# A change to a kernel

A Trainium2 kernel in raw Bass. Each change is traced through the code before it is run; then its result is given, and at the end why.

## The inputs

From the reference program:

~~~python
D_MODEL = 1024
BATCH = 1
SEQ = 256
DEPTH = 1
DA_HEADS = 8
DA_HEAD_DIM = 64
DA_V_DIM = 2 * DA_HEAD_DIM
DA_QK_W = DA_HEADS * 2 * DA_HEAD_DIM
DA_V_W = DA_HEADS * DA_V_DIM
Q_BLOCK = 128
DIL_PAIRS = ((128, 1), (512, 4), (2048, 16))
DIL_HEADS_PER_GROUP = 4
DIL_HEADS = DIL_HEADS_PER_GROUP * len(DIL_PAIRS)
DIL_HEAD_DIM = 64
DIL_W = DIL_HEADS * DIL_HEAD_DIM
DIL_OUT_W = DIL_HEADS_PER_GROUP * DIL_HEAD_DIM
N_BRANCH = 2
IN_COLS = 2 * DA_QK_W + DA_V_W + 3 * DIL_W + N_BRANCH * D_MODEL
ROPE_THETA = 500000.0
ROT_DIM = 16
D_FF = 2816
EPS = 1e-6
NEG = -1e30
N_META = 16
D_HY = 512
HY_GROUPS = 8
HY_SHORT = 3
HY_EMB = 33
HY_BANDS = (HY_EMB - 1) // 2
HY_FFN = 64
HY_TARGET = 1e-2
HY_DECAY_HI = 0.3
HY_DECAY_LO = 1.5
D_RG = 1024
RG_HEADS = 8
RG_HEAD_DIM = D_RG // RG_HEADS
RG_CONV = 4
RG_C = 8.0
PEER_HEADS = 8
N_KEYS = 128
N_EXPERTS = N_KEYS * N_KEYS
D_KEY = 256
D_HALF = D_KEY // 2
PEER_TOPK = 16
PEER_CHUNK = 16
D_IN = 3 * D_HY + 2 * D_RG + 2 * D_MODEL
def setup_inputs(seed=0):
    out = dict(first_inputs(seed))
    for name, value in second_inputs(seed + 1).items():
        if name != "x":
            out[name + "_2"] = value
    return out
def setup_inputs(seed=0):
    import zlib
    import numpy as np
    out = dict(_drawn_inputs(seed))
    spreads = {}
    factors = {'g_final_2': 8.287,
     'g_mix_2': 2.815,
     'b_gate_2': 7.675,
     'hy_conv_b_2': 2.895,
     'hy_b1_2': 2.889,
     'hy_freq_2': 8.0,
     'rg_gate_b_2': 27.47,
     'g_ffn_2': 30.728,
     'rg_conv_b_2': 6.03}
    for name, (base, spread) in spreads.items():
        noise = np.random.default_rng([zlib.crc32(name.encode()), seed]).standard_normal(out[name].shape)
        drawn = base * np.exp(spread * noise) if base else spread * noise
        out[name] = __import__('jax').numpy.asarray(drawn.astype(out[name].dtype))
    for name, factor in factors.items():
        out[name] = (out[name] * factor).astype(out[name].dtype)
    return out
~~~

## The kernel

This version passes the check below. Parts that the changes do not touch are left out, as marked.

~~~python
import math
from contextlib import ExitStack
import numpy as np
import concourse.bass as bass
from concourse import mybir
F32 = mybir.dt.float32
F32R = mybir.dt.float32r
I32 = mybir.dt.int32
U32 = mybir.dt.uint32
BF16 = mybir.dt.bfloat16
ALU = mybir.AluOpType
ACT = mybir.ActivationFunctionType
AX = mybir.AxisListType
P = 128
D = 1024
KT = D // P
T = 256
NM = 16
L = T + NM
FF = 2816
FT = FF // P
EPS = 1e-6
DA_H = 8
DH = 64
DIL = ((1, 64), (4, 64), (16, 64))
DIL_H = 4
# ... lines 27 to 31 left out
HYT = HY // P
HB = 16
FW = 64
RT = D // P
# ... lines 36 to 43 left out
NS = 6
NW = 3
EARLY = 4
CW = 1024
# ... lines 48 to 54 left out
START, N_CHUNKS = {}, 0
for _name, _n in STAGES:
    START[_name] = N_CHUNKS
    N_CHUNKS += _n
def _split_plan():
    by, hi, lo, before, slot = [], [], [], [], []
# ... lines 61 to 112 left out
def build(nc, x_d, meta_d, pos_d, stream_d, cols_d, w1_d, w2_d, w3_d, zt_d, decay_d, dft_d, idft_d, mask_d, sq_d, keys_d, out_d):
    with ExitStack() as ctx:
# ... lines 115 to 120 left out
        def sem(name):
            return ctx.enter_context(nc.semaphore(name))
# ... lines 123 to 125 left out
        sq = sb("sq", [P, KT, L])
        cols = sb("cols", [P, N_COLS])
        square = sb("square", [P, 3, P])
        ident, swap, ones = square[:, 0, :], square[:, 1, :], square[:, 2, :]
        stat = sb("stat", [P, 2, 32])
        rstd_out = sb("rstd_out", [P, L])
        root_t, rstd_t = stat[:, 0, 0:3], stat[:, 1, 0:3]
        sub_root_t, sub_rstd_t = stat[:, 0, 16:32], stat[:, 1, 16:32]
        small = sb("small", [P, 256])
# ... lines 135 to 140 left out
        ring_lo = over("ring_lo", "ring", 0, [P, NS, CW])
# ... lines 142 to 150 left out
        ps = ctx.enter_context(nc.psum_tensor("ps", [P, 8, 512], F32))
# ... lines 152 to 164 left out
        def col(name, n=0):
            at = COL[name] + n
            return cols[:, at:at + 1]
# ... lines 168 to 202 left out
        raw, rot = s.take(2, T), s.take(2, T)
        qk = s.take(28, T)
        va, vd = s.take(2, D), s.take(2, 3 * DIL_H * DH)
# ... lines 206 to 216 left out
        ffn_act = ffn_part[:, 0, :, :], ffn_part[:, 1, :, :]
        squared = arena[:, 7424:7424 + KT * T].rearrange("p (a b) -> p a b", a=KT)
        warm = arena[:, 3328:3328 + T]
        eps_half, eps_full, spare = small[:, 240:241], small[:, 241:242], small[:, 242:243]
# ... lines 221 to 260 left out
        assert s.at <= TOP_AT + 42 * NK
        gates_all = arena[:, :].rearrange("p (e t) -> p e t", t=T)
# ... lines 263 to 268 stand in the diff
        lo_pool, lo_dve = sem("lo_pool"), sem("lo_dve")
        h_hi, h_lo = sem("h_hi"), sem("h_lo")
# ... lines 271 to 273 left out
        loaded_cols, loaded_square, loaded_pos = sem("loaded_cols"), sem("loaded_square"), sem("loaded_pos")
# ... lines 275 to 278 left out
        sq_ready, sq_added = sem("sq_ready"), sem("sq_added")
        ssq_ready, std_ready = sem("ssq_ready"), sem("std_ready")
        rstd_ready, rstd_spread = sem("rstd_ready"), sem("rstd_spread")
# ... lines 282 to 287 stand in the diff
        flt_pe, flt_arg, flt_sin, flt_k = sem("flt_pe"), sem("flt_arg"), sem("flt_sin"), sem("flt_k")
        lam_prod, lam_sum, lam_exp = sem("lam_prod"), sem("lam_sum"), sem("lam_exp")
# ... lines 290 to 292 left out
        qk_ready = sem("qk_ready")
        va_copied, vd_copied, gate_copied = sem("va_copied"), sem("vd_copied"), sem("gate_copied")
# ... lines 295 to 315 left out
        tok_summed, tok_std, tok_rstd = sem("tok_summed"), sem("tok_std"), sem("tok_rstd")
# ... lines 317 to 319 left out
        def acc(n):
            return ps[:, n // 2, (n % 2) * T:(n % 2 + 1) * T]
# ... lines 322 to 327 left out
        def real(buf, k):
            return buf[:, k, NM:L]
        def ffn_up(base, j):
            return base + (1 if j == 0 else 3 * j)
        def ffn_down(base, j):
            return base + (3 * FT - 1 if j == FT - 1 else 3 * j + 4)
        def hi_part(c):
            if c >= START["experts"]:
                return peer_hi[:, SLOT[c], :]
            if SLOT[c] >= 2 * NW:
# ... lines 338 to 348 stand in the diff
            return ps[:, (1, 3)[n] if n < 2 else 4 + n % 2, :]
        def squares_at(n):
            return squared if n in (0, 2, 4) else sq
# ... lines 352 to 366 left out
            return sum(1 for n in range(N_EARLY, e) if joins(n))
        def joins(e):
# ... lines 369 to 374 stand in the diff
            return ps[:, 4 + 2 * t + b, j * P:(j + 1) * P]
        def quad_bank(q):
# ... lines 377 to 379 left out
        def _(sp):
            def part(n):
# ... lines 382 to 384 left out
            part(0)
            part(1)
# ... lines 387 to 391 left out
            sp.dma_start(square[:], sq_d).then_inc(loaded_square, 16)
# ... lines 393 to 409 left out
        def _(pool):
# ... lines 411 to 443 left out
            pool.wait_ge(x_ready, 8 * 4)
# ... lines 445 to 459 left out
        def _(act_e):
# ... lines 461 to 466 left out
            act_e.dma_start(cols[:], cols_d).then_inc(loaded_cols, 16)
# ... lines 468 to 474 stand in the diff
            def sqrt_table():
                A(spare, eps_full, ACT.Sqrt)
            def gained(n, name, half):
                for k in range(KT):
                    if k == 2:
                        root(n, T, half)
                    A(h[:, k, 0:T], acc(k), ACT.Copy, scale=col(name, k)).then_inc(gy_ready, 1)
# ... lines 482 to 496 stand in the diff
                    act_e.wait_ge(chunk_done, later(BEFORE[c] + 1, i, step))
                A(hi_part(c), ring[:, c % NS, :], ACT.Copy).then_inc(hi_ready, 1)
            todo = [0]
            def hi_to(c):
                for n in range(todo[0], c + 1):
                    if BY[n]:
                        hi(n)
                todo[0] = c + 1
            def input_hi(ready, w=T):
                for k in range(KT):
                    act_e.wait_ge(h_ready, ready + k + 1)
                    A(h_parts[0][:, k, L - w:L], h[:, k, L - w:L], ACT.Copy).then_inc(h_hi, 1)
# ... lines 509 to 511 left out
            for k in range(KT):
                if k % 2 == 0:
                    act_e.wait_ge(loaded_part[k // 2], 16)
                A(h_parts[0][:, k, NM:L], real(x, k), ACT.Copy, scale=col("g_pre_ffn1", k)).then_inc(h_hi, 1)
# ... lines 516 to 526 left out
            def ffn(f, base):
# ... lines 528 to 561 left out
                with act_e.Fori(0, (FT - plain) // 2) as i:
                    for m in (plain, plain + 1):
                        turn(m, i, 2)
                todo[0] = base + 3 * FT + 2
            ffn(0, START["ffn1"])
# ... lines 567 to 584 stand in the diff
                hi_to(START["qk"] + n + 5)
                between(n)
            hi_to(START["vd"] + 4)
            act_e.wait_ge(chunk_done, START["vd"])
            act_e.wait_ge(r_kept, 2)
# ... lines 590 to 595 stand in the diff
                    act_e.wait_ge(da_mixed, 2 * (hd - 1))
                for c in range(2):
                    for q in range(2):
                        A(da_p[:, hd % 2, 2 * c + q, :], ps[:, 2 * (hd % 2) + c, q * T:(q + 1) * T], ACT.Exp,
                          bias=small[:, 64 + 8 * (hd % 2) + 2 * c + q:65 + 8 * (hd % 2) + 2 * c + q], scale=DH ** -0.5,
                          accum_out=small[:, 80 + 8 * (hd % 2) + 2 * c + q:81 + 8 * (hd % 2) + 2 * c + q]).then_inc(da_exp, 1)
            da_exps(0)
            for hd in range(DA_H):
                if hd + 1 < DA_H:
                    da_exps(hd + 1)
                hi_to(START["gates"] + hd + 3)
# ... lines 607 to 609 left out
                A(da_at[:, hd % 2, :], ps[:, 6, :], ACT.Copy).then_inc(da_tcopied, 1)
            def dl_exps(j):
                act_e.wait_ge(dl_nbias, j + 1)
                o = 98 + 10 * (j % 2)
                for q in range(2):
                    A(dl_p[j % 2][:, :, q, :], dl_p[j % 2][:, :, q, :], ACT.Exp, bias=small[:, o + 2 + q:o + 3 + q], scale=DH ** -0.5,
                      accum_out=small[:, o + 6 + q:o + 7 + q]).then_inc(dl_exp, 1)
# ... lines 617 to 639 left out
            for hd in range(DA_H):
                act_e.wait_ge(oa_ready, hd + 1)
                A(oa_parts[:, 0, hd, :], oa[:, hd, :], ACT.Copy).then_inc(oa_hi, 1)
# ... lines 643 to 647 left out
            for n in range(KT):
                hi_to(START["proj_a"] + n + 3)
                act_e.wait_ge(merged_ready, n + 1)
                A(merged_parts[:, 0, n, :], mix_bank(n), ACT.Copy).then_inc(merged_hi, 1)
            for b in range(KT // 2):
                hi_to(START["out1"] + 2 * b + 4)
                if b == KT // 2 - 1:
                    hi_to(START["ffn2"] + 3)
                    sqrt_table()
                act_e.wait_ge(chunk_done, START["out1"] + 2 * b + 2)
                squared_in(3, 2 * b, acc(2 * b))
                squared_in(3, 2 * b + 1, acc(2 * b + 1))
            gained(3, "g_post_mix", False)
            for k in range(KT):
                act_e.wait_ge(x_ready, KT + k + 1)
                scaled_hi(4, k, "g_pre_ffn2")
            hi_to(START["ffn2"] + 4)
            root(4, T)
# ... lines 666 to 679 stand in the diff
            for n in range(RT):
                if n < EARLY:
                    act_e.wait_ge(early_scaled, n + 1)
                else:
                    act_e.wait_ge(chunk_done, START["rgx"] + n + 1)
                for d in range(2):
                    A(xc[d][:, n, :], in2_bank(n)[:, 0 if d == 0 else NM:L], ACT.Identity, scale=col("rg_conv_w_2", 4 * d * RT + n), bias=col("rg_conv_b_2", d * RT + n)).then_inc(rg_tap, 1)
                hi_to(START["rgx"] + n + 5)
            for n in range(12):
                part = (2, 1, 0)[n // 4] * HYT + n % 4
                act_e.wait_ge(chunk_done, START["hyena"] + n + 1)
                A(hu[:, n, :], in2_bank(RT + n)[:, 0:L], ACT.Identity, scale=col("hy_conv_w_2", 12 + part), bias=col("hy_conv_b_2", part)).then_inc(hy_tap, 1)
                hi_to(min(START["hyena"] + n + 5, START["rggate"] - 1))
            for d in range(2):
                for g in range(2):
                    for t in range(RT):
# ... lines 696 to 701 left out
                        A(r_g[d][:, t, :] if g == 0 else gate, gate, ACT.Sigmoid, bias=col("rg_gate_b_2", n)).then_inc(rg_sig, 1)
# ... lines 703 to 810 left out
            def expert(done, buf):
                act_e.wait_ge(chunk_done, done)
                A(ge_p[:, buf, :], ps[:, 4 + buf, 0:T], ACT.Gelu_apprx_tanh).then_inc(gelu_ready, 1)
            def tokens_out(t):
                act_e.wait_ge(xt_turned, t + 1)
                for b in range(2):
                    A(x_tok[:, t, b * 512:(b + 1) * 512], ps[:, 6 + b, :], ACT.Copy).then_inc(xt_ready, 1)
# ... lines 818 to 830 left out
            def out_of(t):
                for j in range(4):
                    if j == 0:
                        act_e.wait_ge(tok_turned, 2 * t + 1)
# ... lines 835 to 849 stand in the diff
        @block.vector
        def _(dve):
            steps = [0]
            V = nc.vector
            def link(ins):
                steps[0] += 1
# ... lines 856 to 873 stand in the diff
                for k in range(1, KT):
                    add_square(n, k, w)
                    after(k)
# ... lines 877 to 880 left out
            def norm_in(n, name, src, dst, w):
# ... lines 882 to 884 left out
                for k in range(KT):
                    V.scalar_tensor_tensor(dst(k), src(k), col(name, k), rstd(w), ALU.mult, ALU.mult).then_inc(h_ready, 1)
            def residual(n):
# ... lines 888 to 899 stand in the diff
            def scaled_lo(use, k, name):
                dve.wait_ge(h_hi, use * KT + k + 1)
                V.scalar_tensor_tensor(h_parts[1][:, k, NM:L], real(x, k), col(name, k), h_parts[0][:, k, NM:L].bitcast(F32), ALU.mult, ALU.subtract).then_inc(h_lo, 1)
# ... lines 903 to 910 left out
            def input_lo(use, w=T):
                for k in range(KT):
                    dve.wait_ge(h_hi, use * KT + k + 1)
                    V.tensor_tensor(h_parts[1][:, k, L - w:L], h[:, k, L - w:L], h_parts[0][:, k, L - w:L].bitcast(F32), ALU.subtract).then_inc(h_lo, 1)
            def lo(c, i=0, his=0, los=0):
                dve.wait_ge(hi_ready, later(HI[c], i, his))
                V.tensor_tensor(ring_lo[:, c % NS, :], ring[:, c % NS, :], hi_part(c).bitcast(F32), ALU.subtract).then_inc(lo_dve, 1)
# ... lines 918 to 950 left out
            def ffn(f, base):
                def one(n, done, buf):
# ... lines 953 to 961 left out
                    V.tensor_tensor(ffn_act[1][:, buf, :], up, ffn_act[0][:, buf, :].bitcast(F32), ALU.subtract).then_inc(act_ready, 1)
# ... lines 963 to 968 left out
                if f == 0:
                    for n in (1, 2):
                        V.tensor_tensor(small[:, n - 1:n], col(f"lambda_q{n}"), col(f"lambda_k{n}"), ALU.mult).then_inc(lam_prod, 1)
                    V.scalar_tensor_tensor(small[:, 32:48], lam, -1.0, lam, ALU.mult, ALU.max).then_inc(lam_e, 1)
# ... lines 973 to 982 left out
                with dve.Fori(0, (FT - plain) // 2) as i:
# ... lines 984 to 991 stand in the diff
            keep_rstd(2)
# ... lines 993 to 995 left out
            def between(n):
# ... lines 997 to 1013 left out
                if n == 25:
                    dve.wait_ge(lam_exp, 2)
# ... lines 1016 to 1029 left out
                    V.tensor_scalar(small[:, 160:176], pl, RG_C, None, ALU.mult).then_inc(sp_ready, 1)
                    V.tensor_scalar(small[:, 176:192], pl, -RG_C, None, ALU.mult).then_inc(sp_ready, 1)
            for n in range(28):
                dve.wait_ge(chunk_done, START["qk"] + n + 1)
                straight = qk_bank(n)[:, 0:T]
                link(V.stream_shuffle(ps[:, 6 + n % 2, 0:T], straight, HALVES))
                link(V.tensor_tensor(straight, straight, rope_c, ALU.mult))
                link(V.tensor_tensor(rot[:, n % 2, :], ps[:, 6 + n % 2, 0:T], rope_s, ALU.mult))
# ... lines 1038 to 1047 stand in the diff
            def da_max(hd):
                dve.wait_ge(da_scores, hd + 1)
                o = 8 * (hd % 2)
                link(V.tensor_reduce(small[:, 48 + o:52 + o], ps[:, 2 * (hd % 2):2 * (hd % 2) + 2, :].rearrange("p c (q k) -> p c q k", q=2), AX.X, ALU.max, negate=True))
                V.tensor_scalar(small[:, 64 + o:68 + o], small[:, 48 + o:52 + o], DH ** -0.5, None, ALU.mult).then_inc(da_nbias, 1)
            def da_mix(hd):
                dve.wait_ge(da_exp, 4 * (hd + 1))
                o = 80 + 8 * (hd % 2)
                link(V.reciprocal(small[:, o:o + 4], small[:, o:o + 4]))
                link(V.tensor_scalar(small[:, o + 2:o + 4], small[:, o + 2:o + 4], small[:, 7:8], None, ALU.mult))
                if hd >= 2:
                    dve.wait_ge(da_turned, hd - 1)
                for q in range(2):
                    link(V.tensor_scalar(da_t[:, q, :], da_p[:, hd % 2, 2 + q, :], small[:, o + 2 + q:o + 3 + q], None, ALU.mult))
                    V.scalar_tensor_tensor(da_a[:, hd % 2, q, :], da_p[:, hd % 2, q, :], small[:, o + q:o + q + 1], da_t[:, q, :], ALU.mult, ALU.add).then_inc(da_mixed, 1)
# ... lines 1063 to 1127 left out
            for n in range(KT):
                link(V.tensor_tensor(merged[:, n, :], acc(n), sg[:, 8 + n, :], ALU.mult))
# ... lines 1130 to 1136 left out
            add_squares(3)
            residual(3)
            add_squares(4, lambda k: scaled_lo(2, k - 3, "g_pre_ffn2") if k >= 3 else None)
            for k in range(KT - 3, KT):
                scaled_lo(2, k, "g_pre_ffn2")
# ... lines 1142 to 1149 stand in the diff
                    inverse(6, L)
                early_low(0, k, early_rgx, x[:, k, :], NORMS[6])
            norm_in(6, NORMS[6], lambda k: x[:, k, :], lambda k: h[:, k, :], L)
            def scale_early(n):
                dve.wait_ge(chunk_done, START["rgx"] + n + 1)
# ... lines 1155 to 1158 left out
            for n in range(RT):
# ... lines 1160 to 1162 left out
                src = in2_bank(n)
                for j in range(1, 4):
                    if j > 1:
                        dve.wait_ge(dve_step, steps[0] - 1)
                    V.scalar_tensor_tensor(xc[0][:, n, j:L], src[:, 0:L - j], col("rg_conv_w_2", j * RT + n), xc[0][:, n, j:L], ALU.mult, ALU.add).then_inc(dve_step, 1)
# ... lines 1168 to 1176 left out
            for n in range(12):
                dve.wait_ge(hy_tap, n + 1)
                src = in2_bank(RT + n)
                part = (2, 1, 0)[n // 4] * HYT + n % 4
# ... lines 1181 to 1434 left out
            def expert(tile, n, buf, part):
                dve.wait_ge(gelu_ready, n)
                V.tensor_tensor(act_p[:, buf, :], ge_p[:, buf, :], tile, ALU.mult).then_inc(act_gated, 1)
                dve.wait_ge(act_gated, n + (2 * FT - NA))
                V.tensor_copy(peer_part[0][:, part, :], act_p[:, buf, :]).then_inc(act_hi, 1)
                dve.wait_ge(act_hi, n + 2 * FT)
                V.tensor_tensor(peer_part[1][:, part, :], act_p[:, buf, :], peer_part[0][:, part, :].bitcast(F32), ALU.subtract).then_inc(peer_act, 1)
# ... lines 1442 to 1450 left out
                    expert(gates_all[:, bass.ds(i * 6 + (NA + m), 1), :].rearrange("p a t -> p (a t)"), i * 6 + (NA + m + 1), m % 2, m % 3)
            lo(base + 2 * NK - 1)
# ... lines 1453 to 1468 stand in the diff
            def out_of(t):
                dve.wait_ge(tok_turned, 2 * t + 2)
                for j in range(4):
                    V.tensor_scalar(h[:, 4 + j, NM + t * P:NM + (t + 1) * P], turned_back(t, 1, j), col(NORMS[8], 4 + j), None, ALU.mult).then_inc(out_dve, 1)
# ... lines 1473 to 1479 left out
        def _(pe):
            M = nc.tensor.matmul
            def land(c):
                pe.wait_ge(landed[c % NS], 16 * (c // NS + 1))
# ... lines 1484 to 1490 left out
            def product(out, c, cols_at, parts, start, stop):
                w_hi, w_lo = hi_part(c)[:, cols_at:cols_at + P], ring_lo[:, c % NS, cols_at:cols_at + P]
                M(out, w_hi, parts[0], start=start, stop=False, skip_group_check=True)
                M(out, w_hi, parts[1], start=False, stop=False, skip_group_check=True)
                return M(out, w_lo, parts[0], start=False, stop=stop, skip_group_check=True)
            def tile(c, out, parts, ready=None, beside=None):
                low(c)
                for k in range(KT):
                    if ready:
                        pe.wait_ge(ready[0], ready[1] + k + 1)
                    ins = product(out, c, k * P, parts(k), k == 0, k == KT - 1)
# ... lines 1502 to 1506 left out
            def h_real(k):
# ... lines 1508 to 1510 left out
            def spread(out, column, tn):
# ... lines 1512 to 1524 stand in the diff
            def warm_up(n):
                for _ in range(n):
                    M(ps[:, 6, T:T + P], ident, ident, start=True, stop=True)
            def opening(first, outs, begins, parts, hi_sem, lo_sem, seen, n=None, late=(0, 0, 0, 0), w=T, sum_at=None, spread_at=None):
                for step in range(KT + max(late)):
                    if step < KT:
                        pe.wait_ge(hi_sem, seen + step + 1)
                    for m, out in enumerate(outs):
                        c, k = first + m, step - late[m]
                        if not 0 <= k < KT:
                            continue
                        if k == 0:
                            low(c)
                        M(out, hi_part(c)[:, k * P:(k + 1) * P], parts(k)[0], start=(k == 0 and begins[m]), stop=False, skip_group_check=True)
                        M(out, ring_lo[:, c % NS, k * P:(k + 1) * P], parts(k)[0], start=False, stop=False, skip_group_check=True)
                    if step == sum_at:
                        sum_of(n, w)
                    if step == spread_at:
                        spread_rstd(n, w)
                if n is not None and sum_at is None:
                    sum_of(n, w)
                for pair in range(0, len(outs), 2):
                    for k in range(KT):
                        pe.wait_ge(lo_sem, seen + k + 1)
                        for m in (pair, pair + 1):
                            ins = M(outs[m], hi_part(first + m)[:, k * P:(k + 1) * P], parts(k)[1], start=False, stop=(k == KT - 1), skip_group_check=True)
                            if k == KT - 1:
                                ins.then_inc(chunk_done, 1)
                    if n is not None and pair == 0 and spread_at is None:
                        spread_rstd(n, w)
# ... lines 1555 to 1557 left out
            def ffn(f, base):
                def half(j, buf, part, i=0, step=0, beside=None):
                    c = ffn_up(base, j) - 1 + part
                    low(c, i, step)
                    for k in range(KT):
                        if j == 0 and part == 0:
                            pe.wait_ge(h_lo, k + 1)
# ... lines 1565 to 1568 left out
                def norm_beside(k):
                    if k == 1:
                        pe.wait_ge(loaded_square, 16)
                        sum_of(0)
                    if k == 6:
                        spread_rstd(0)
                def first(j, buf, i=0, step=0):
                    half(j, buf, 0, i, step)
                    half(j, buf, 1, i, step)
# ... lines 1578 to 1590 stand in the diff
                    pe.wait_ge(act_ready, i * 2 + (f * FT + m) if step else f * FT + m)
                    second(m - 1, (m - 1) % 2, False, False, i, step)
# ... lines 1593 to 1597 left out
                else:
                    opening(base, [ps[:, 4 + m // 2, m % 2 * T:(m % 2 + 1) * T] for m in range(4)], (True, False, True, False), h_real, h_hi, h_lo, 2 * KT, 4)
                pe.wait_ge(act_ready, f * FT + 1)
                second(0, 0, True, False)
                plain = 2
                if f == 0:
# ... lines 1604 to 1607 left out
                    M(ps[0:FW, 7, 0:L], w1[0:2 * HB + 1, :], zt[0:2 * HB + 1, :], start=True, stop=True).then_inc(flt_pe, 1)
# ... lines 1609 to 1611 left out
                    M(ps[0:FW, 7, 0:L], w2[0:FW, :], hdn[0:FW, :], start=True, stop=True).then_inc(flt_pe, 1)
# ... lines 1613 to 1615 left out
                with pe.Fori(0, (FT - plain) // 2) as i:
                    for m in (plain, plain + 1):
# ... lines 1618 to 1626 stand in the diff
                    pe.wait_ge(qk_ready, 6)
                if n in (8, 11, 14):
# ... lines 1629 to 1634 left out
                    for d in range(2):
                        ins = M(ps[0:tn, 1 + d, :], hdn[0:FW + 1, t0:t0 + tn], w3[0:FW + 1, d * HY:(d + 1) * HY], start=True, stop=True)
                    ins.then_inc(flt_pe, 1)
                if n in (17, 20, 23):
                    m = (n - 17) // 3
                    f0, fn = LT[m]
                    pe.wait_ge(flt_k, 6 + 2 * m)
                    for d, src in ((0, ksum), (1, kdif)):
# ... lines 1643 to 1657 stand in the diff
                    turned = m + 1
            pe.wait_ge(flt_k, 12)
            pe.wait_ge(qk_ready, 26)
            for name, width, b0 in (("va", D, 0), ("vd", 3 * DIL_H * DH, 4)):
                if b0:
                    pe.wait_ge(qk_ready, 28)
# ... lines 1664 to 1685 left out
                ins = tile(START["gates"] + n, gate_bank(n), h_real, None, beside)
# ... lines 1687 to 1789 left out
            opening(START["out1"], [acc(0), acc(1)], (True, False), merged_of, merged_hi, merged_lo, 0)
            for n in range(2, KT):
                tile(START["out1"] + n, acc(n), merged_of).then_inc(chunk_done, 1)
            sum_of(3)
# ... lines 1794 to 1801 stand in the diff
                if n >= 6:
                    pe.wait_ge(rg_conv, n - 5)
                tile(START["rgx"] + n, in2_bank(n)[:, 0:L], h_all, (h_lo, 3 * KT) if n == EARLY else None).then_inc(chunk_done, 1)
# ... lines 1805 to 1810 left out
            for d in range(2):
                w = L if d == 0 else T
                for g in range(2):
                    c = START["rggate"] + 2 * d + g
                    land(c)
                    for t in range(RT):
# ... lines 1817 to 1823 left out
                        M(side_bank(n)[:, 0:w], ring[:, c % NS, t * P:(t + 1) * P], xc[d][:, t, :], start=True, stop=True).then_inc(rg_gated if t < RT - 1 else chunk_done, 1)
# ... lines 1825 to 1913 left out
            def second(e, begin=False, end=False, i=0, step=0, los=0):
# ... lines 1915 to 1917 left out
                for t in range(2):
                    a_hi, a_lo = (part[:, e % 3, t * P:(t + 1) * P] for part in peer_part)
                    for b in range(2):
                        w_hi, w_lo = (part[:, b * 512:(b + 1) * 512] for part in (hi_part(c), ring_lo[:, c % NS, :]))
# ... lines 1922 to 1991 left out
def _stream(i):
# ... lines 1993 to 2002 left out
    qa, ka, va, qd, kd, vd, ga, gb = (w[:, a:b] for a, b in zip(cuts[:-1], cuts[1:]))
# ... lines 2004 to 2046 left out
def _constants():
# ... lines 2048 to 2070 left out
    sq = np.stack([np.eye(P, dtype=f32), swap, np.ones((P, P), f32)], 1)
# ... lines 2072 to 2096 left out
~~~

## The check

Each version is built for the chip and then run in the instruction-level simulator with its race detector on. The run must end, and the outputs must be finite and agree with the reference within bounds. A version can fail by a data race, a semaphore race, a deadlock, NaN or inf, wrong values, a read of memory that it has not written, or a refusal by the build. The simulator fills memory that was never written with NaN and refuses most reads of bytes that still belong to an earlier tile.

## Change 1, to the kernel above

~~~diff
--- before.py
+++ after.py
@@ -263,6 +263,8 @@
         x_tok = arena[:, 0:2 * D].rearrange("p (a d) -> p a d", a=2)
         sq_tok = sq.rearrange("p k l -> p (k l)")[:, 0:D]
         sum_t, part_t = small[:, 244:247], small[:, 247:248]
+        y_tok = h.rearrange("p k l -> p (k l)")[:, 0:2 * D].rearrange("p (a d) -> p a d", a=2)
+        root_of = raw[:, :, 0:P]
         landed = [sem(f"landed{i}") for i in range(NS)]
         chunk_done = sem("chunk_done")
         hi_ready = sem("hi_ready")
@@ -282,6 +284,7 @@
         sub_rstd, sub_spread = sem("sub_rstd"), sem("sub_spread")
         early_hi, early_lo, early_scaled = sem("early_hi"), sem("early_lo"), sem("early_scaled")
         h_ready, x_ready = sem("h_ready"), sem("x_ready")
+        y_kept, diag_ready, y_turned = sem("y_kept"), sem("diag_ready"), sem("y_turned")
         y_done, gy_ready, r_kept, scaled, eps_set = sem("y_done"), sem("gy_ready"), sem("r_kept"), sem("scaled"), sem("eps_set")
         warm_set = sem("warm_set")
         loaded_part = [sem(f"loaded_part{n}") for n in range(KT // 2)]
@@ -338,11 +341,11 @@
                 return low_hi[:, SLOT[c] - 2 * NW, :]
             return main_hi[:, SLOT[c], :] if SLOT[c] < NW else more_hi[:, SLOT[c] - NW, :]
         def qk_bank(n):
-            return ps[:, (4, 5, 0, 1, 2, 3)[n] if n < 6 else (4, 5, 0, 3)[(n - 6) % 4], :]
+            return ps[:, (4, 5, 2, 3, 0, 1)[n] if n < 6 else (4, 5, 3, 0)[(n - 6) % 4], :]
         def mix_bank(n):
             return ps[:, 4 + n % 4, 0:T]
         def in2_bank(n):
-            return ps[:, (4, 5, 0, 1, 2, 3)[n % 6], :]
+            return ps[:, (4, 5, 2, 3, 0, 1)[n % 6], :]
         def side_bank(n):
             return ps[:, (6, 7, 4, 5)[n % 4], :]
         def wq_bank(n):
@@ -369,6 +372,10 @@
             return min(q for q in range(QUADS + 1) if up_to(q) > e)
         def late_bank(e):
             return ps[:, 2 + e % 2 if e < NA - AFTER else 4 + e % 2, :]
+        def sums_before(n):
+            return (0, 2, 3, 4, 6, 7).index(n)
+        def turned_x(k):
+            return ps[:, (6, 7, 0, 1)[k // 2], (k % 2) * T:(k % 2 + 1) * T]
         def by_token(t, b):
             return ps[:, 2 * t + b, :]
         def turned_back(t, b, j):
@@ -468,7 +475,7 @@
             def squared_in(n, k, src, w=T):
                 A(squares_at(n)[:, k, 0:w] if k else running(n, w), src, ACT.Square).then_inc(sq_ready, 1)
             def root(n, w, half=False):
-                act_e.wait_ge(ssq_ready, n + 1)
+                act_e.wait_ge(ssq_ready, sums_before(n) + 1)
                 for p, c in token_tiles(w):
                     ins = A(root_t[0:p, c], ps[0:p, 6, c], ACT.Sqrt, scale=(4.0 if half else 1.0) / D, bias=(eps_half if half else eps_full)[0:p, :])
                 ins.then_inc(std_ready, 1)
@@ -482,15 +489,15 @@
             def scaled_hi(n, k, name):
                 A(h_parts[0][:, k, NM:L], real(x, k), ACT.Copy, scale=col(name, k)).then_inc(h_hi, 1)
                 squared_in(n, k, real(x, k))
-            def down_squares(n, f, base):
-                for b in range(KT // 2):
-                    if b < KT // 2 - 1:
-                        act_e.wait_ge(y_done, 3 * f + b + 1)
+            def token_roots(f, base):
+                for t in range(2):
+                    if t == 0:
+                        act_e.wait_ge(y_done, 2 * f + 1)
                     else:
-                        hi_to(base + 3 * FT + 3)
                         act_e.wait_ge(chunk_done, base + 3 * FT)
-                    squared_in(n, 2 * b, acc(2 * b))
-                    squared_in(n, 2 * b + 1, acc(2 * b + 1))
+                    A(sq_tok, ps[:, 2 * t:2 * t + 2, :].rearrange("p b n -> p (b n)"), ACT.Square, accum_out=sum_t[:, t:t + 1]).then_inc(tok_summed, 1)
+                    act_e.wait_ge(tok_summed, 2 * f + t + 1)
+                    A(root_t[:, t:t + 1], sum_t[:, t:t + 1], ACT.Sqrt, scale=4.0 / D, bias=eps_half).then_inc(tok_std, 1)
             def hi(c, i=0, step=0):
                 act_e.wait_ge(landed[c % NS], later(16 * (c // NS + 1), i, step // NS * 16))
                 if BEFORE[c] is not None:
@@ -567,18 +574,18 @@
             act_e.dma_start(mask, mask_d).then_inc(loaded_mask, 16)
             sqrt_table()
             hi_to(START["qk"] + 2)
-            down_squares(1, 0, START["ffn1"])
-            gained(1, "g_post_ffn1", True)
-            hi_to(START["qk"] + 4)
+            token_roots(0, START["ffn1"])
+            hi_to(START["qk"] + 3)
             for k in range(KT):
                 act_e.wait_ge(x_ready, k + 1)
                 scaled_hi(2, k, "g_pre_mix")
+            hi_to(START["qk"] + 4)
             root(2, T)
             hi_to(START["qk"] + 5)
             def between(n):
                 if n == 0:
                     act_e.wait_ge(lam_sum, 1)
-                    A(small[:, 4:6], ps[:, 3, 0:2], ACT.Exp).then_inc(lam_exp, 1)
+                    A(small[:, 4:6], ps[:, 1, 0:2], ACT.Exp).then_inc(lam_exp, 1)
                     act_e.wait_ge(lam_e, 1)
                     A(small[:, 16:32], small[:, 32:48], ACT.Exp, scale=-1.0).then_inc(lam_exp, 1)
             for n in range(28):
@@ -590,6 +597,10 @@
             for b in range(4):
                 A(va[:, b // 2, (b % 2) * 512:(b % 2 + 1) * 512], ps[:, b, :], ACT.Copy, scale=rstd_t[:, b // 2:b // 2 + 1]).then_inc(va_copied, 1)
             hi_to(START["gates"] + 2)
+            act_e.wait_ge(chunk_done, START["gates"])
+            for b in range(4):
+                c0, cn = (b % 2) * 512, (512, 256)[b % 2]
+                A(vd[:, b // 2, c0:c0 + cn], ps[:, 4 + b, 0:cn], ACT.Copy, scale=rstd_t[:, b // 2:b // 2 + 1]).then_inc(vd_copied, 1)
             def da_exps(hd):
                 act_e.wait_ge(da_nbias, hd + 1)
                 if hd >= 2:
@@ -666,14 +677,14 @@
             ffn(1, START["ffn2"])
             sqrt_table()
             hi_to(START["rgx"] + 2)
-            down_squares(5, 1, START["ffn2"])
-            gained(5, "g_post_ffn2", True)
-            hi_to(START["rgx"] + 4)
+            token_roots(1, START["ffn2"])
+            hi_to(START["rgx"] + 3)
             act_e.wait_ge(loaded_small, 16 * N_SMALL)
             for k in range(KT):
                 act_e.wait_ge(x_ready, 2 * KT + k + 1)
                 A(early_rgx[0][:, k, :], x[:, k, :], ACT.Copy, scale=col(NORMS[6], k)).then_inc(early_hi, 1)
                 squared_in(6, k, x[:, k, :], L)
+            hi_to(START["rgx"] + 4)
             root(6, L)
             hi_to(START["rgx"] + 5)
             input_hi(0, L)
@@ -835,15 +846,15 @@
                     A(h[:, j, NM + t * P:NM + (t + 1) * P], turned_back(t, 0, j), ACT.Copy, scale=col(NORMS[8], j)).then_inc(out_act, 1)
             act_e.wait_ge(xt_added, 2)
             A(sq_tok, x_tok[:, 0, :], ACT.Square, accum_out=sum_t[:, 0:1]).then_inc(tok_summed, 1)
-            act_e.wait_ge(tok_summed, 1)
+            act_e.wait_ge(tok_summed, 5)
             A(root_t[:, 0:1], sum_t[:, 0:1], ACT.Sqrt, scale=1.0 / D, bias=eps_full).then_inc(tok_std, 1)
             act_e.wait_ge(xt_added, 3)
             A(sq_tok[:, 0:512], x_tok[:, 1, 0:512], ACT.Square, accum_out=sum_t[:, 1:2]).then_inc(tok_summed, 1)
-            act_e.wait_ge(tok_summed, 2)
+            act_e.wait_ge(tok_summed, 6)
             A(part_t, sum_t[:, 1:2], ACT.Identity, scale=1.0 / D, bias=eps_full).then_inc(tok_summed, 1)
             act_e.wait_ge(xt_added, 4)
             A(sq_tok[:, 512:1024], x_tok[:, 1, 512:1024], ACT.Square, accum_out=sum_t[:, 2:3]).then_inc(tok_summed, 1)
-            act_e.wait_ge(tok_summed, 4)
+            act_e.wait_ge(tok_summed, 8)
             A(root_t[:, 1:2], sum_t[:, 2:3], ACT.Sqrt, scale=1.0 / D, bias=part_t).then_inc(tok_std, 1)
             out_of(0)
             out_of(1)
@@ -856,18 +867,18 @@
                 ins.then_inc(dve_step, 1)
                 dve.wait_ge(dve_step, steps[0])
             def inverse(n, w):
-                dve.wait_ge(std_ready, n + 1)
+                dve.wait_ge(std_ready, sums_before(n) + 1)
                 for p, c in token_tiles(w):
                     ins = V.reciprocal(rstd_t[0:p, c], root_t[0:p, c])
                 ins.then_inc(rstd_ready, 1)
             def inverse_root(n, w):
                 if n != 6:
                     inverse(n, w)
-                dve.wait_ge(rstd_spread, n + 1)
+                dve.wait_ge(rstd_spread, sums_before(n) + 1)
             def add_square(n, k, w=T):
-                dve.wait_ge(sq_ready, KT * n + k + 1)
+                dve.wait_ge(sq_ready, KT * sums_before(n) + k + 1)
                 if k > 1:
-                    dve.wait_ge(sq_added, (KT - 1) * n + k - 1)
+                    dve.wait_ge(sq_added, (KT - 1) * sums_before(n) + k - 1)
                 total = running(n, w)
                 V.tensor_tensor(total if k < KT - 1 else squares_at(n)[:, 0, 0:w], total, squares_at(n)[:, k, 0:w], ALU.add).then_inc(sq_added, 1)
             def add_squares(n, after=lambda k: None, w=T):
@@ -888,12 +899,32 @@
                 inverse_root(n, T)
                 for k in range(KT + 1):
                     if k < KT:
-                        dve.wait_ge(gy_ready, n // 2 * KT + (k | 1) + 1)
+                        dve.wait_ge(gy_ready, (k | 1) + 1)
                         V.tensor_tensor(acc(k), h[:, k, 0:T], rstd(T), ALU.mult).then_inc(dve_step, 1)
                         steps[0] += 1
                     if k:
                         dve.wait_ge(dve_step, steps[0] - (k < KT))
                         V.tensor_tensor(real(x, k - 1), real(x, k - 1), acc(k - 1), ALU.add).then_inc(x_ready, 1)
+            def root_diagonal(f, t):
+                dve.wait_ge(tok_std, 2 * f + t + 1)
+                V.reciprocal(rstd_t[:, t:t + 1], root_t[:, t:t + 1]).then_inc(tok_rstd, 1)
+                dve.wait_ge(tok_rstd, 2 * f + t + 1)
+                V.tensor_scalar(root_of[:, t, :], ident, rstd_t[:, t:t + 1], None, ALU.mult).then_inc(diag_ready, 1)
+            def residual_by_token(f, base, name):
+                def keep(t, b):
+                    V.tensor_copy(y_tok[:, t, b * 512:(b + 1) * 512], by_token(t, b)).then_inc(y_kept, 1)
+                dve.wait_ge(y_done, 2 * f + 1)
+                keep(0, 0)
+                keep(0, 1)
+                dve.wait_ge(y_done, 2 * f + 2)
+                keep(1, 0)
+                root_diagonal(f, 0)
+                dve.wait_ge(chunk_done, base + 3 * FT)
+                keep(1, 1)
+                root_diagonal(f, 1)
+                for k in range(KT):
+                    dve.wait_ge(y_turned, KT * f + k + 1)
+                    V.scalar_tensor_tensor(real(x, k), turned_x(k), col(name, k), real(x, k), ALU.mult, ALU.add).then_inc(x_ready, 1)
             def early_low(seen, k, parts, src, name):
                 dve.wait_ge(early_hi, seen + k + 1)
                 V.scalar_tensor_tensor(parts[1][:, k, :], src, col(name, k), parts[0][:, k, :].bitcast(F32), ALU.mult, ALU.subtract).then_inc(early_lo, 1)
@@ -984,8 +1015,8 @@
                     for m in (plain, plain + 1):
                         turn_of(m, i, 2)
             ffn(0, START["ffn1"])
-            add_squares(1)
-            residual(1)
+            dve.wait_ge(loaded_square, 16)
+            residual_by_token(0, START["ffn1"], "g_post_ffn1")
             add_squares(2, lambda k: scaled_lo(1, k - 3, "g_pre_mix") if k >= 3 else None)
             for k in range(KT - 3, KT):
                 scaled_lo(1, k, "g_pre_mix")
@@ -1038,10 +1069,6 @@
                 V.tensor_tensor(qk[:, n, :], rot[:, n % 2, :], straight, ALU.add).then_inc(qk_ready, 1)
                 dve.wait_ge(qk_ready, n + 1)
                 between(n)
-            dve.wait_ge(chunk_done, START["gates"])
-            for b in range(4):
-                c0, cn = (b % 2) * 512, (512, 256)[b % 2]
-                V.tensor_scalar(vd[:, b // 2, c0:c0 + cn], ps[:, 4 + b, 0:cn], rstd_t[:, b // 2:b // 2 + 1], None, ALU.mult).then_inc(vd_copied, 1)
             def gate_scale(n):
                 dve.wait_ge(chunk_done, START["gates"] + n + 1)
                 V.tensor_tensor(sg[:, n, :], gate_bank(n), rstd_out[:, 0:T], ALU.mult).then_inc(gate_copied, 1)
@@ -1142,8 +1169,7 @@
             lo(START["ffn2"] + 4)
             keep_rstd(4)
             ffn(1, START["ffn2"])
-            add_squares(5)
-            residual(5)
+            residual_by_token(1, START["ffn2"], "g_post_ffn2")
             add_squares(6, w=L)
             for k in range(KT):
                 if k == KT // 2:
@@ -1453,16 +1479,16 @@
             def add_tokens(t):
                 if t == 0:
                     dve.wait_ge(xt_ready, 4)
-                    dve.wait_ge(y_done, 7)
+                    dve.wait_ge(y_done, 5)
                 else:
                     dve.wait_ge(chunk_done, N_CHUNKS)
                 for b in range(2):
                     piece = x_tok[:, t, b * 512:(b + 1) * 512]
                     V.tensor_tensor(piece, piece, by_token(t, b), ALU.add).then_inc(xt_added, 1)
             def scale_tokens(t):
-                dve.wait_ge(tok_std, t + 1)
+                dve.wait_ge(tok_std, 4 + t + 1)
                 V.reciprocal(rstd_t[:, t:t + 1], root_t[:, t:t + 1]).then_inc(tok_rstd, 1)
-                dve.wait_ge(tok_rstd, t + 1)
+                dve.wait_ge(tok_rstd, 4 + t + 1)
                 for b in range(2):
                     piece = x_tok[:, t, b * 512:(b + 1) * 512]
                     V.tensor_scalar(piece, piece, rstd_t[:, t:t + 1], None, ALU.mult).then_inc(tok_scaled, 1)
@@ -1512,13 +1538,13 @@
                 return M(out, column.to_broadcast([tn, P]), ident[0:tn, 0:tn], start=True, stop=True)
             def sum_of(n, w=T):
                 if n:
-                    pe.wait_ge(std_ready, n)
-                pe.wait_ge(sq_added, (KT - 1) * (n + 1))
+                    pe.wait_ge(std_ready, sums_before(n))
+                pe.wait_ge(sq_added, (KT - 1) * (sums_before(n) + 1))
                 for t, (t0, tn) in enumerate(LT[0:2] if w == T else LT):
                     ins = M(ps[0:tn, 6, t:t + 1], squares_at(n)[:, 0, t0:t0 + tn], ones[:, 0:1], start=(t == 0), stop=True, skip_group_check=True)
                 ins.then_inc(ssq_ready, 1)
             def spread_rstd(n, w=T):
-                pe.wait_ge(rstd_ready, n + 1)
+                pe.wait_ge(rstd_ready, sums_before(n) + 1)
                 for t, (t0, tn) in enumerate(LT[0:2] if w == T else LT):
                     ins = spread(ps[:, 7, t0:t0 + tn], rstd_t[0:tn, t:t + 1], tn)
                 ins.then_inc(rstd_spread, 1)
@@ -1578,13 +1604,16 @@
                 def second(j, buf, begin, end, i=0, step=0):
                     c = ffn_down(base, j)
                     low(c, i, step)
-                    for t in range(KT):
-                        ins = product(acc(t), c, t * P, (ffn_act[0][:, buf, :], ffn_act[1][:, buf, :]), begin and t % 2 == 0, end)
-                        if end and t % 2 and t < KT - 1:
-                            ins.then_inc(y_done, 1)
+                    for t in range(2):
+                        a_hi, a_lo = (part[:, buf, t * P:(t + 1) * P] for part in ffn_act)
+                        for b in range(2):
+                            w_hi, w_lo = (part[:, b * 512:(b + 1) * 512] for part in (hi_part(c), ring_lo[:, c % NS, :]))
+                            M(by_token(t, b), a_hi, w_hi, start=begin, stop=False)
+                            M(by_token(t, b), a_hi, w_lo, start=False, stop=False)
+                            ins = M(by_token(t, b), a_lo, w_hi, start=False, stop=end)
+                            if end and t + b == 1:
+                                ins.then_inc(y_done, 1)
                     ins.then_inc(chunk_done, 1)
-                    if end:
-                        sum_of(4 * f + 1)
                 def turn(m, i=0, step=0):
                     pe.wait_ge(act_ready, i * 2 + (f * FT + m - 1) if step else f * FT + m - 1)
                     first(m, m % 2, i, 2 * step)
@@ -1618,9 +1647,16 @@
                         turn(m, i, 2)
                 pe.wait_ge(act_ready, f * FT + FT)
                 second(FT - 1, (FT - 1) % 2, False, True)
+            def turn_back(f):
+                for t in range(2):
+                    pe.wait_ge(y_kept, 4 * f + 2 * t + 2)
+                    pe.wait_ge(diag_ready, 2 * f + t + 1)
+                    for k in range(KT):
+                        ins = M(turned_x(k)[:, t * P:(t + 1) * P], y_tok[:, t, k * P:(k + 1) * P], root_of[:, t, :], start=True, stop=True)
+                        if t:
+                            ins.then_inc(y_turned, 1)
             ffn(0, START["ffn1"])
-            spread_rstd(1)
-            warm_up(6)
+            turn_back(0)
             def between(n):
                 if n == 8:
                     pe.wait_ge(iota_ready, 1)
@@ -1643,15 +1679,15 @@
                         for k, (t0, tn) in enumerate(LT):
                             ins = M(ps[0:fn, 1 + d, :], dft[0:tn, k, d, f0:f0 + fn], src[0:tn, k, :], start=(k == 0), stop=(k == 2))
                     ins.then_inc(flt_pe, 1)
-            opening(START["qk"], [qk_bank(m)[:, 0:T] for m in range(4)], (True,) * 4, h_real, h_hi, h_lo, KT, 2, (0, 0, 2, 4))
+            opening(START["qk"], [qk_bank(m)[:, 0:T] for m in range(4)], (True,) * 4, h_real, h_hi, h_lo, KT, 2, (0, 0, 0, 2))
             pe.wait_ge(lam_prod, 2)
-            M(ps[:, 3, 0:2], ones, small[:, 0:2], start=True, stop=True).then_inc(lam_sum, 1)
+            M(ps[:, 1, 0:2], ones, small[:, 0:2], start=True, stop=True).then_inc(lam_sum, 1)
             turned = 0
             for n in range(4, 28):
                 if n == 5:
                     pe.wait_ge(lam_exp, 1)
                 elif n > 5:
-                    pe.wait_ge(qk_ready, n - 5 if n < 9 else n - 3)
+                    pe.wait_ge(qk_ready, n - 5 if n < 8 else n - 4 if n == 8 else n - 3)
                 tile(START["qk"] + n, qk_bank(n)[:, 0:T], h_real).then_inc(chunk_done, 1)
                 for m in range(turned, min(turned + 2, n)):
                     between(m + 1)
@@ -1794,8 +1830,7 @@
             spread_rstd(3)
             warm_up(6)
             ffn(1, START["ffn2"])
-            spread_rstd(5)
-            warm_up(6)
+            turn_back(1)
             opening(START["rgx"], [in2_bank(m)[:, 0:L] for m in range(4)], (True,) * 4, lambda k: (early_rgx[0][:, k, :], early_rgx[1][:, k, :]),
                     early_hi, early_lo, 0, 6, (0, 0, KT, KT), L, KT + 1, KT + 6)
             for n in range(4, RT):
~~~

### Trace

1. Hunks in order.
- Names: `y_tok` = first 2048 floats per partition of `h`; `root_of = raw[:, :, 0:P]` in the arena.
- Semaphores `y_kept`, `diag_ready`, `y_turned`.
- `qk_bank`, `in2_bank`: banks 0,1 and 2,3 swap order; steady cycle (4,5,3,0).
- `sums_before`, `turned_x` (banks 6,7,0,1, two k per bank).
- ACT: `root` count; `down_squares` becomes `token_roots` (banks 0-3, `sq_tok`, `sum_t`, `root_t`); `hi_to` calls moved; lambda read in bank 1; `vd` copies moved from DVE to ACT; final `tok_summed` counts.
- DVE: norm counts; `gy_ready` count; `root_diagonal`, `residual_by_token`; `y_done` 7 to 5; `tok_std`, `tok_rstd` plus 4.
- PE: `sum_of`, `spread_rstd` counts; `second` by token into banks 0-3; `turn_back`; opening lateness (0,0,0,2); lambda bank 1; `qk_ready` waits.

2. Norm counts. The remaining norms are 0,2,3,4,6,7, so `sums_before` gives 0..5. Norm 2: `sq_ready` 8+k+1 follows eight squares of norm 0; `sq_added` 7+k-1; `std_ready` wait 2; `rstd_spread` wait 2. Norm 6: index 4, so 32+k+1 after 0,2,3,4. Norms 1 and 5 no longer increment these. `gy_ready` is now incremented only by `gained(3, ...)`, so (k|1)+1 is right. Closed.

3. Token counters. Each `token_roots` adds two to `tok_summed` and `tok_std`; after two calls both are 4. The final waits 5, 6, 8 match square, square, then part plus square. `tok_rstd` gets two per `root_diagonal` pair, 4 before `scale_tokens`. In `second`, `t + b == 1` holds at (0,1) and (1,0), so `y_done` gains 2 per ffn, 4 in all, and 5 replaces 7. The expert increment itself is in left-out lines; the old 7 = 6+1 agrees.

4. Arithmetic. `M(by_token(t, b), a_hi, w_hi)` has tokens as output partitions and 512 outputs, one full bank. Each bank is its own group, `start=begin`, so no group's clear disturbs another. In `turn_back`, lhsT = y[token, d], rhs = diagonal of 1/root, so out[d, token] = y·rstd. Then `scalar_tensor_tensor` multiplies by the gain and adds x. With scale 4/D and `eps_half` the half factor is kept as before. Transposed halves use `start=True, stop=True` with no accumulation, so clearing bits is harmless. Shapes are right: 2048 ≤ 8·272.

5. Memory of the new names. `y_tok` is written by four `keep` copies; PE waits `y_kept` 4f+2 and 4f+4, and both pieces of a tile are in. `root_of` is fully written by `V.tensor_scalar(root_of[:, t, :], ident, ...)` and `diag_ready` 2f+t+1 covers it. `ident` on DVE is covered by `dve.wait_ge(loaded_square, 16)`. Whether `raw` overlaps live FFN bytes depends on arena offsets left out. `sq_tok` twice on ACT is separated by the `tok_summed` wait.

6. Does PE overwrite banks 0,1 in `turn_back` while ACT squares them? `diag_ready` 1 needs `tok_std` 1, issued after the first square's sum was awaited; `y_kept` 2 covers DVE's copies. For t=1, `y_kept` 4 and `diag_ready` 2 cover banks 2,3, so the opening into banks 2 and 3 is safe.

7. qk banks. n=4 takes bank 0, n=5 takes bank 1 after `lam_exp` 1, which covers the lambda read. n=6: bank 4, last n=0, wait 1. n=7: bank 5, n=1, wait 2. n=8: bank 3, n=3, needs 4, wait n-4 = 4. n=9: bank 0, n=4, needs 5, wait 6. n=12: bank 3, n=8, needs 9, wait 9. Banks 1 and 2, for the filter, held n=5 and n=2; `qk_ready` 6 covers both. Closed.

8. Opening lateness. Chunk 3 starts at step 2. `hi_to(START["qk"] + 3)` precedes the `scaled_hi` calls. Chunk qk+4's hi precedes `root(2, T)`, which PE reaches through `sum_of(2)` without that chunk. Low parts are produced in left-out lines. The printed order shows no cycle.

9. `vd` on ACT: it waits `chunk_done` START["gates"] after `hi_to(START["gates"] + 2)`, so the vd chunks' high parts are already issued. Four increments of `vd_copied` remain. ACT reads PSUM and writes SBUF, legal. `rstd_t` was already read there by `va`.

10. Do ACT and DVE read one PSUM bank together? Both are released by `y_done` 2f+1: ACT runs `A(sq_tok, ps[:, 2 * t:2 * t + 2, :]...)` over banks 0,1 while DVE runs `keep(0, 0)` on bank 0 and `keep(0, 1)` on bank 1. Nothing orders them. The Trainium skill's PSUM page counts two engines on one bank × quadrant as a collision, reads against reads included, with wrong data mostly returned. The same happens at t=1: `keep(1, 1)` reads bank 3 after `chunk_done`, which also releases ACT's square of banks 2,3. A checker that needs a write in the pair might let this pass, so the next place matters.

11. Does DVE read a bank PE is still writing? `turned_x(0)` is bank 6 columns 0:256 and `turned_x(1)` is bank 6 columns 256:512. PE in the t=1 pass issues k=0 with `ins.then_inc(y_turned, 1)`, then immediately k=1, with no wait between. DVE waits `dve.wait_ge(y_turned, KT * f + k + 1)`, that is 1 for k=0, f=0, and reads bank 6 columns 0:256 over all partitions. PE's k=1 matmul writes bank 6 columns 384:512 in the same quadrants. The bytes are disjoint, the bank is the same, and a PE write meets a DVE read. The same holds for k=2 with bank 7, k=4 with bank 0, k=6 with bank 1, and again for f=1 at 9, 11, 13, 15.

12. Could timing or another wait order step 11's pair? DVE comes from `root_diagonal(f, 1)`, whose `diag_ready` is what lets PE begin t=1, so DVE is already waiting at `y_turned` when k=0 lands. PE has eight matmuls queued back to back. Nothing delays DVE until k=1 is done. The residual at norm 3 waits `(k | 1) + 1`, releasing DVE only when both halves of a bank are finished, and `out1` waits `2 * b + 2`; this new wait has no such pairing. The PSUM page's rule guards by bank, not address. The suspicion stands.

13. Weighing. Counts, layout, banks 4,5,2,3,0,1 and queue order close. Two unordered bank sharings remain in ffn1's tail: ACT and DVE reading banks 0-3 together, met first, and DVE reading banks 6,7,0,1 beside PE's write to the other half, the firmer one. Both are PSUM bank conflicts. The left-out arena offset of `raw` is a lesser doubt. The forecast is a race report on a PSUM bank.

Verdict before the run: it fails with a data race (chance of passing: 24 in 100).

### Result

The version failed with a data race.

~~~text
PsumBankConflict: PSUM bank conflict (core 0): Activation READ(ps) and the earlier DVE READ(ps) both use PSUM bank 0, partitions 0-31, and nothing orders them: the earlier instruction is DVE instruction #158 and engine Activation is only synchronized with DVE instructions through #157.
Prior Instruction I-3170 : DVE TensorCopy wait:S[y_done]>=1 out=[dt.float32@h_set:[[2176, 128], [1, 512]]] in=[dt.float32@ps_set:[[4096, 128], [1, 512]]]  update:S[y_kept]++1
Current Instruction I-975 : ACT Activation wait:S[y_done]>=1 out=[dt.float32@sq_set:[[2176, 128], [1, 1024]], dt.float32@small_set+244:[[256, 128], [1, 1]]] in=[dt.float32@ps_set:[[4096, 128], [1, 1024]], 0, 1, 0] func=ActivationFunctionType.Square  update:S[tok_summed]++1
~~~

## Trying a fix

Step 10 found it: the message's DVE #158, I-3170, is `keep(0, 0)`, and Activation I-975 is the `sq_tok` square; both wait only `y_done` >= 1 and read bank 0. Each square must wait for its tile's `y_kept`. Step 11's `y_turned` pair needs a whole-bank wait too.

~~~diff
--- before.py
+++ after.py
@@ -496,4 +496,5 @@
                     else:
                         act_e.wait_ge(chunk_done, base + 3 * FT)
+                    act_e.wait_ge(y_kept, 4 * f + 2 * t + 2)
                     A(sq_tok, ps[:, 2 * t:2 * t + 2, :].rearrange("p b n -> p (b n)"), ACT.Square, accum_out=sum_t[:, t:t + 1]).then_inc(tok_summed, 1)
                     act_e.wait_ge(tok_summed, 2 * f + t + 1)
@@ -924,5 +925,5 @@
                 root_diagonal(f, 1)
                 for k in range(KT):
-                    dve.wait_ge(y_turned, KT * f + k + 1)
+                    dve.wait_ge(y_turned, KT * f + (k | 1) + 1)
                     V.scalar_tensor_tensor(real(x, k), turned_x(k), col(name, k), real(x, k), ALU.mult, ALU.add).then_inc(x_ready, 1)
             def early_low(seen, k, parts, src, name):
~~~

The squares now wait for `y_kept` 4f+2 and 4f+4. The first two copies need no ACT result, and `keep(1, 1)` needs only the first root, so no cycle forms. `(k | 1) + 1` reaches 8 per ffn, exactly what `turn_back` supplies, and releases DVE once both halves of a bank are written. The remaining risk is the arena place of `raw`, which left-out lines fix, and the moved `vd` copies. Chance of passing: 77 in 100.

The patched version passed the check.

The pass confirms that `y_kept` orders each tile's two readers, with no deadlock from the added waits. It does not prove the `y_turned` hunk, which no run tested alone, nor was the version run on a chip. The patch cures the fault and gives up the overlap of square and copies within a tile. The "must wait" of the text before the patch is too strong: DVE's copies waiting for `tok_summed` could also order the pair.

## Why change 1 failed

The rule, stated by the message and by the Trainium skill's PSUM page, is that two engines may not use one bank and quadrant unordered, reads against reads included.

In the earlier version DVE wrote `acc(k)` only after `gy_ready` at (k | 1) + 1 for norm 1, when ACT had finished both halves of the bank.

On a chip the harm comes where the two reads overlap in time: with overlapping streams the page measures ScalarE-read with VectorE-read raising PSUM_COLLISION on 20 of 20 executes, with mostly wrong data.

The trace in hindsight. Step 10 decided it. Its doubt that a checker "that needs a write in the pair might let this pass" is answered by the report of two reads. Step 13 is false in calling the step 11 pair "the firmer one": both are unordered, and the page gives 20 of 20 for each kind.

No run reported step 11's pair, because the first run stopped earlier and the patched version already waits for both halves of a bank.

The patched version keeps the counts of step 3, the use of `sq_tok` and `root_of` in step 5 and the order in step 8, so its pass supports what those steps took from left-out lines.

To carry over. When a change lets a second engine use a PSUM bank, list for every bank and 32-partition quadrant the reads and writes of each engine, and require an order between any two on different engines, even if both only read or their bytes are disjoint.
